# A change to a kernel

A Trainium2 kernel in Tile. Each change is traced through the code before it is run; then its result is given, and at the end why.

## The inputs

From the reference program:

~~~python
D_MODEL = 1024
BATCH = 1
SEQ = 512
DEPTH = 2
DEC_BATCH = 1
DEC_SEQ = 256
PAST_LEN = 128
D_MIX = D_MODEL
N_GROUPS = 4
W_GROUP = D_MIX // N_GROUPS
H_A = 4
NOPE_A = 64
ROPE_A = 32
V_A = W_GROUP // H_A
Q_LORA = 192
KV_LORA = 128
H_B = 4
DK_B = 32
DV_B = W_GROUP // H_B
W_C = W_GROUP
H_C = 4
BW_C = W_C // H_C
CONV_W = 4
CONV_PAD_L = CONV_W // 2
LRU_C = 8.0
H_D = 4
KV_H_D = 2
HD_D = W_GROUP // H_D
GRID_W = 64
ROPE_THETA = 500000.0
ROPE_FRAC = 4
MLA_ROPE_THETA = 10000.0
AXIAL_THETA = 10000.0
Q_BLOCK = 128
EPS = 1e-6
IN_SIZES = (Q_LORA, KV_LORA, ROPE_A, W_GROUP,
            H_B * 2 * DK_B, H_B * 2 * DK_B, H_B * DV_B, W_GROUP,
            W_C, W_GROUP,
            H_D * HD_D, KV_H_D * HD_D, KV_H_D * HD_D, W_GROUP)
N_IN = sum(IN_SIZES)
kernel_name = 'hybrid_hymba_encoder_two_groups'
~~~

The reference program's inputs, by name, type and shape:

~~~text
x_prompt: float32 [1, 512, 1024]
x_sample: float32 [1, 256, 1024]
c_prompt: float32 [1, 1024]
c_sample: float32 [1, 1024]
ada_w: float32 [2, 1024, 3072]
ada_b: float32 [2, 3072]
norm_g: float32 [2, 1024]
w_in: float32 [2, 1024, 2912]
mla_q_norm: float32 [2, 192]
mla_w_uq: float32 [2, 192, 384]
mla_kv_norm: float32 [2, 128]
mla_w_ukv: float32 [2, 128, 512]
diff_lambda: float32 [2, 4, 32]
diff_subln: float32 [2, 64]
lru_conv_w: float32 [2, 4, 256]
lru_conv_b: float32 [2, 256]
lru_wa: float32 [2, 2, 4, 64, 64]
lru_ba: float32 [2, 2, 256]
lru_wx: float32 [2, 2, 4, 64, 64]
lru_bx: float32 [2, 2, 256]
lru_lambda: float32 [2, 2, 256]
gqa_q_norm: float32 [2, 64]
gqa_k_norm: float32 [2, 64]
w_out: float32 [2, 1024, 1024]
final_norm: float32 [1024]
~~~

## The kernel

This version passes the check below. Parts that the changes do not touch are left out, as marked.

~~~python
import math
from contextlib import ExitStack
import numpy as np
import concourse.bass as bass
import concourse.tile as tile
from concourse import mybir
from concourse._compat import with_exitstack
F32 = mybir.dt.float32
F32R = mybir.dt.float32r
I32 = mybir.dt.int32
BF16 = mybir.dt.bfloat16
AF = mybir.ActivationFunctionType
ALU = mybir.AluOpType
AX = mybir.AxisListType
P = 128
D = 1024
KC = 8
T = 768
NT = 6
DEPTH = 2
EPS = 1e-6
GRP = ((0, 512), (512, 256))
GTILES = ((0, 1, 2, 3), (4, 5))
POS = (0, 1, 2, 3, 0, 1)
ROT_A = ["acc", "s", "acc", "s", "tr", "tr"]
WO_ORD = ((1, 0), (0, 1), (1, 1))
F_C = 2.0
ROT_B = ["acc", "s", "acc", "s", "tr", "tr"]
START = (("x", 0), ("w", 0), ("w", 2), ("x", 1), ("w", 1), ("w", 3), ("a",), ("a",), ("h", 0, 0), ("a",), ("a",), ("h", 0, 1), ("h", 1, 0), ("h", 1, 1))
ROT_C = ["acc", "s", "acc", "s", "tr", "tr"]
GO_D, GO_A, GO_B = (0, 1), (0, 1), (0, 1)
KORD = (4, 5, 6, 7, 0, 1, 2, 3)
F_D, F_A, F_B = 1.5, .4, 1.2
MIX_A, MIX_B = (3,), (0, 2, 1)
TCH = (("qd", 256), ("kdvd", 288), ("vb", 256), ("qb", 256), ("kb", 256), ("a", 320))
OFF = {}
_o = 0
for _n, _s in (("qa", 192), ("kva", 128), ("kra", 32), ("ga", 256), ("qb", 256), ("kb", 256),
               ("vb", 256), ("gb", 256), ("xc", 256), ("gc", 256), ("qd", 256), ("kd", 128),
               ("vd", 128), ("gd", 256)):
    OFF[_n] = (_o, _s)
    _o += _s
PR_NG, PR_SH, PR_SC, PR_CW, PR_CB, PR_BA, PR_BX, PR_LAM, PR_QN, PR_KN, PR_N = (
    0, 8, 16, 24, 32, 34, 38, 42, 46, 48, 49)
BR_GQ, BR_DL, BR_SUB, BR_N = 0, 256, 384, 448
@with_exitstack
def body(ctx, tc, I, O, dbg=None):
    nc = tc.nc
    dbg = dbg or {}
    pool = ctx.enter_context(tc.tile_pool(name="sb", bufs=1))
    ppool = ctx.enter_context(tc.tile_pool(name="ps", bufs=2, space=bass.MemoryType.PSUM))
    dpool = ctx.enter_context(tc.tile_pool(name="dr", bufs=1, space=bass.MemoryType.DRAM))
    BUFS = {"ws": 4, "wh": 5, "wl": 5, "b": 34, "a": 32, "p": 6, "pth": 3, "ptl": 3, "rot": 2,
            "ob": 2, "tmp": 2, "t1": 4}
    cnt = [0]
    def sb(shape, dt=F32, tag=None, bufs=None):
        cnt[0] += 1
        nm = f"{tag or 'c'}_{cnt[0]}"
        tag = tag or nm
        return pool.tile(list(shape), dt, name=nm, tag=tag, bufs=bufs or BUFS.get(tag, 1))
    PBUFS = {"acc": 2, "s": 2, "tr": 3, "pv": 1}
    rot_acc = ["acc"]
    def ps(tag):
        cnt[0] += 1
        if tag == "acc":
            rot_acc.append(rot_acc.pop(0))
            tag = rot_acc[-1]
        return ppool.tile([P, 512], F32, name=f"{tag}_{cnt[0]}", tag=tag, bufs=PBUFS[tag])
    def gt(g, dt=F32R):
        n = GRP[g][1]
        return sb([P, n], dt, tag="ba"[g])
    def act(out, in_, f=AF.Copy, **kw):
        return nc.scalar.activation(out, in_, f, **kw)
    V = nc.vector
    G = nc.gpsimd
    ident = sb([P, P])
    nc.sync.dma_start(ident, I["ident"])
    c8 = sb([P, 2, 4, 8])
    nc.sync.dma_start(c8, I["rope8"])
    c32 = sb([P, 2, 4, 32])
    nc.sync.dma_start(c32, I["rope32"])
    bones = sb([P, 2])
    nc.sync.dma_start(bones, I["bones"])
    cT = sb([P, KC, 2])
    nc.sync.dma_start(cT, I["cT"])
# ... lines 86 to 93 left out
    Z = sb([P, 512])
    G.memset(Z, 0.0)
    xd = dpool.tile([T, D], F32, name="xd", tag="xd")
    gd = dpool.tile([2 * DEPTH, D], F32, name="gd", tag="gd")
    def rsqrt(ss, n, scale):
# ... lines 99 to 106 left out
        for _ in range(3):
            V.scalar_tensor_tensor(t, y, -0.5, y, op0=ALU.mult, op1=ALU.mult)
            V.tensor_tensor(t, t, v, op=ALU.mult)
            V.scalar_tensor_tensor(y, t, 1.5, y, op0=ALU.add, op1=ALU.mult)
        return y
    def split_w(w, shape, th="wh", tl="wl", eng=None):
        hi = sb(shape, F32R, tag=th) if isinstance(th, str) else th
        act(hi, w)
        lo = sb(shape, F32R, tag=tl) if isinstance(tl, str) else tl
        (eng or G).tensor_tensor(lo, w, hi.bitcast(F32), op=ALU.subtract)
        return hi, lo
    def ada_load(l, j, k, tag):
        w = sb([P, 512], tag=tag)
        nc.sync.dma_start(w, I["ada"][l, j, :, k * 512:(k + 1) * 512])
        return w
    def ada_chunk(l, j, evac, deep):
        acc = ps("acc")
        for k in range(KC):
            w = deep[j][k] if deep else ada_load(l, j, k, "ws")
            hi, lo = split_w(w, [P, 512], eng=V if k % 2 else G)
            nc.tensor.matmul(acc[:4], cs[:, k], hi, start=(k == 0), stop=False)
            nc.tensor.matmul(acc[:4], cs[:, k], lo, start=False, stop=(k == KC - 1))
        evac(acc)
    def ada_affine(l, PR, A, B, deep=None):
        for j in (0, 2, 1, 3):
            def evac(acc):
                row = sb([4, 512], tag="tmp")
                V.tensor_copy(row, acc[:4])
                tr = ps("tr")
                for i in range(4):
                    nc.tensor.matmul(tr[:, 2 * i:2 * i + 2], row[:, i * P:(i + 1) * P], sum4, start=True, stop=True)
                src = tr[:, :8].rearrange("p (k g) -> p k g", g=2)
                ks = slice((j % 2) * 4, (j % 2) * 4 + 4)
                if j < 2:
                    b = PR[:, PR_SH:PR_SH + 8][:, ks].unsqueeze(2).to_broadcast([P, 4, 2])
                    V.tensor_tensor(B[:, ks], src, b, op=ALU.add)
                else:
                    b = PR[:, PR_SC:PR_SC + 8][:, ks].unsqueeze(2).to_broadcast([P, 4, 2])
                    g = PR[:, PR_NG:PR_NG + 8][:, ks].unsqueeze(2).to_broadcast([P, 4, 2])
                    V.tensor_tensor(A[:, ks], src, b, op=ALU.add)
                    V.tensor_scalar(A[:, ks], A[:, ks], 1.0, None, op0=ALU.add)
                    V.tensor_tensor(A[:, ks], A[:, ks], g, op=ALU.mult)
            ada_chunk(l, j, evac, deep)
            yield
    def ada_gate(l):
        for j in range(2):
            c = slice(j * 512, (j + 1) * 512)
            def evac(acc):
                b2 = sb([2, 512], tag="t5")
                nc.sync.dma_start(b2, I["adabg"][l, :, c].to_broadcast([2, 512]))
                row = sb([4, 512], tag="tmp")
                V.tensor_copy(row, acc[:4])
                rows = ps("acc")
                nc.tensor.matmul(rows[:2], sum4, row, start=True, stop=True)
                V.tensor_tensor(b2, rows[:2], b2, op=ALU.add)
                nc.sync.dma_start(gd[2 * l:2 * l + 2, c], b2)
            ada_chunk(l, 4 + j, evac, None)
            yield
    def load_split(src, n, kg, ncol, tl="wl", th="wh"):
        his, los = [], []
        for q in range(n):
            w = sb([P, kg, ncol], tag="ws")
            nc.sync.dma_start(w, src(q))
            hi, lo = split_w(w, [P, kg, ncol], th, tl)
            his.append(hi)
            los.append(lo)
        return his, los
    def mm3(out, sh, sl, mh, ml, first, last):
        nc.tensor.matmul(out, sh, mh, start=first, stop=False)
        nc.tensor.matmul(out, sh, ml, start=False, stop=False)
        nc.tensor.matmul(out, sl, mh, start=False, stop=last)
    def dump(name, t):
        if name in dbg:
            nc.sync.dma_start(dbg[name], t)
    def norm_stats(xs):
        ss = sb([P, 2], tag="ss", bufs=4)
        for i, x in enumerate(xs):
            junk = sb([P, 512], BF16, tag="tmp")
            act(junk, x, AF.Square, accum_out=ss[:, i:i + 1])
        G.tensor_tensor(ss[:, 0:1], ss[:, 0:1], ss[:, 1:2], op=ALU.add)
        return rsqrt(ss[:, 0:1], 1, 1.0 / D)
    def modulate(g, xns, A, B, h, ks=range(KC)):
        t0, n = GRP[g]
        for k in ks:
            tr = ps("tr")
            for i, xn in enumerate(xns):
                nc.tensor.transpose(tr[:, i * P:(i + 1) * P], xn[k // 4][:, (k % 4) * P:(k % 4 + 1) * P], ident)
            f = sb([P, 512], tag="tmp")
            act(f[:, :n], tr[:, :n], AF.Identity, scale=A[:, k, g:g + 1], bias=B[:, k, g:g + 1])
            hi, lo = gt(g), gt(g)
            V.tensor_copy(hi, f[:, :n])
            V.tensor_tensor(lo, f[:, :n], hi.bitcast(F32), op=ALU.subtract)
            h[0].append(hi)
            h[1].append(lo)
    def params(l):
        PR = sb([P, PR_N], tag="PR", bufs=2)
        nc.sync.dma_start(PR, I["PR"][l])
        return PR
    PR = params(0)
    A, B = (sb([P, KC, 2], tag="ada" + c, bufs=2) for c in "AB")
    deep = {}
    ada0 = ada_affine(0, PR, A, B, deep)
    xn0 = []
    def first_norm(tiles):
        for tt in tiles:
            x = sb([P, D], tag="p")
            nc.sync.dma_start(x, I["x"][tt * P:(tt + 1) * P, :])
            x = [x[:, :512], x[:, 512:]]
            r = norm_stats(x)
            for xh in x:
                V.tensor_scalar(xh, xh, r, None, op0=ALU.mult)
            xn0.append(x)
    H = [([], []) for _ in range(2)]
    for step in START:
# ... lines 221 to 229 left out
    for l in range(DEPTH):
        if l:
            PR = PRn
        BR = sb([P, BR_N], tag="tmp")
        nc.sync.dma_start(BR, I["BR"][l])
        raw = sb([P, 2, 4, 64], tag="rot")
        nc.sync.dma_start(raw, I["rope64"])
        Ct = sb([P, 4, 2, 64], tag="ptl")
        St = sb([P, 4, 2, 64], tag="ptl")
        for qk in range(2):
            for i, dst in enumerate((Ct, St)):
# ... lines 241 to 252 left out
        subS = sb([P, 2, P], tag="subS")
# ... lines 254 to 258 left out
        def token_chunk(ci, evac):
# ... lines 260 to 264 left out
            for tt in range(NT):
                acc = ps("acc")
                g = 0 if tt < 4 else 1
                s = slice(tt * P - GRP[g][0], (tt + 1) * P - GRP[g][0])
                hh, hl = H[g]
                for k in range(KC):
# ... lines 271 to 274 left out
        def feat_tile(m, evac):
            his, los = load_split(
                lambda q: I["wf"][l, m, :, q * 512:(q + 1) * 512].rearrange("p (k c) -> p k c", k=4), 2, 4, P)
            for g, (t0, n) in enumerate(GRP):
                acc = ps("acc")
                hh, hl = H[g]
                for k in range(KC):
                    mm3(acc[:, :n], his[k // 4][:, k % 4], los[k // 4][:, k % 4], hh[k], hl[k], k == 0, k == KC - 1)
                evac(g, t0, n, acc)
                yield
        def split_evac(hi, lo, src, scale=None):
            if scale is None:
                act(hi, src)
                V.tensor_tensor(lo, src, hi.bitcast(F32), op=ALU.subtract)
            else:
                act(hi, src, AF.Copy, scale=scale)
                V.scalar_tensor_tensor(lo, src, scale, hi.bitcast(F32), op0=ALU.mult, op1=ALU.subtract)
        og = [[None] * KC for _ in range(2)]
        def gate_in(k, g):
            return og[g][k]
        def gates(br):
            for m in range(2):
                def evac(g, t0, n, acc):
                    t = sb([P, 512], tag="tmp")
                    act(t[:, :n], acc[:, :n], AF.Tanh, scale=0.5)
                    d = gate_in(2 * br + m, g)
                    if d is None:
                        d = og[g][2 * br + m] = gt(g, F32)
                        V.scalar_tensor_tensor(d, t[:, :n], 1.0, acc[:, :n], op0=ALU.add, op1=ALU.mult)
                    else:
                        V.scalar_tensor_tensor(t[:, :n], t[:, :n], 1.0, acc[:, :n], op0=ALU.add, op1=ALU.mult)
                        V.tensor_tensor(d, d, t[:, :n], op=ALU.mult)
                yield from feat_tile(2 + 2 * br + m, evac)
        def gate_mul(br, m, g, o, f=ALU.mult):
            n = GRP[g][1]
            k = 2 * br + m
            dump(f"o{l}_{br}_{m}_{g}", o[:, :n])
            if og[g][k] is None:
                og[g][k] = o
            else:
                V.tensor_tensor(og[g][k], og[g][k], o[:, :n], op=ALU.mult)
        def softmax(scores, g, h2):
            n = GRP[g][1]
            pt = sb([P, 2, n], tag="p")
            mx = sb([P, 2], tag="mx", bufs=4)
# ... lines 320 to 334 left out
            V.reciprocal(den, den)
            return pt, den
        def transpose_pv(Ps, g, vt, done):
            t0, n = GRP[g]
            nk = n // P
            pv = ps("pv")
            for kt in range(nk):
                tr = ps("tr")
                for qt in range(nk):
                    nc.tensor.transpose(tr[:, qt * P:(qt + 1) * P],
                                        Ps[qt // 2][:, qt % 2, kt * P:(kt + 1) * P], ident)
                ph = sb([P, 512], F32R, tag="pth")
                pl = sb([P, 512], F32R, tag="ptl")
                split_evac(ph[:, :n], pl[:, :n], tr[:, :n])
                v = vt[g][:, kt]
# ... lines 350 to 356 left out
        def o_evac(o, j, pv, n):
            dst = o[64 * j:64 * j + 64, :n]
            act(dst, pv[64:128, :n])
            V.tensor_tensor(dst, pv[:64, :n], dst, op=ALU.add)
        pipe = []
        def push(job):
            pipe.append(job)
            if job:
                job["stacks"]()
            if len(pipe) > 1 and pipe[-2]:
                pipe[-2]["soft"]()
            if len(pipe) > 2:
                j = pipe.pop(0)
                if j:
                    j["pv"]()
        def flush():
            push(None)
            push(None)
            pipe.clear()
        def plain_job(stacks, scores, vt, j, g, o, after):
            n = GRP[g][1]
            st = {}
            def soft():
                st["P"] = []
                for h2 in range(n // 256):
                    pt, den = softmax(lambda out, qt: scores(out, qt, *st["qk"]), g, h2)
                    for i in range(2):
                        if i:
                            act(pt[:, i], pt[:, i], AF.Copy, scale=den[:, i:i + 1])
                        else:
                            V.tensor_scalar(pt[:, i], pt[:, i], den[:, i:i + 1], None, op0=ALU.mult)
                    st["P"].append(pt)
            def pv():
                transpose_pv(st["P"], g, vt, lambda pv: o_evac(o, j, pv, n))
                after()
            return {"stacks": lambda: st.__setitem__("qk", stacks()), "soft": soft, "pv": pv, "w": n // 256}
        def v_tiles(nh):
            return [[gt(g).rearrange("p (t d) -> p t d", d=P) for g in range(2)] for _ in range(nh)]
        def v_split(Vs, tt, src):
            g, i0 = (0, tt) if tt < 4 else (1, tt - 4)
            for i, vt in enumerate(Vs):
                split_evac(vt[g][:, i0, 0:64], vt[g][:, i0, 64:128], src[:, 64 * i:64 * i + 64])
        def transposed(src, g, rows=P):
            tr = ps("tr")
            for i, tt in enumerate(GTILES[g]):
                nc.tensor.transpose(tr[:rows, i * P:(i + 1) * P], src(tt), ident)
            return tr
        def gqa():
            qr = sb([P, NT, 256], tag="rot")
            kr = sb([P, NT, 256], tag="rot")
            ssq = sb([P, NT, 4], tag="ssq")
            ssk = sb([P, NT, 2], tag="ssk")
            Vs = v_tiles(2)
            def rope64(dst, z, ss, tt, qk, nh):
                z3 = z.rearrange("p (h d) -> p h d", h=nh)
                zs = z.rearrange("p (h r d) -> p h r d", r=2, d=32)[:, :, ::-1, :]
                sq = sb([P, 256], tag="t1")
                act(sq[:, :nh * 64], z, AF.Square)
                V.tensor_reduce(ss, sq[:, :nh * 64].rearrange("p (h d) -> p h d", h=nh), axis=AX.X, op=ALU.add)
                ct = Ct[:, POS[tt], qk].unsqueeze(1).to_broadcast([P, nh, 64])
                st = St[:, POS[tt], qk].rearrange("p (r d) -> p r d", r=2).unsqueeze(1).to_broadcast([P, nh, 2, 32])
                a = sb([P, 256], tag="t1")
                V.tensor_tensor(a[:, :nh * 64].rearrange("p (h d) -> p h d", h=nh), z3, ct, op=ALU.mult)
                b = sb([P, 256], tag="t1")
                V.tensor_tensor(b[:, :nh * 64].rearrange("p (h r d) -> p h r d", r=2, d=32), zs, st, op=ALU.mult)
                V.tensor_tensor(dst, a[:, :nh * 64], b[:, :nh * 64], op=ALU.add)
            def evac_q(tt, acc):
                rope64(qr[:, tt], acc[:, :256], ssq[:, tt], tt, 0, 4)
            def evac_k(tt, acc):
                rope64(kr[:, tt, :128], acc[:, :128], ssk[:, tt], tt, 1, 2)
                v_split(Vs, tt, acc[:, 128:256])
                z = acc[:, 256:288]
                a = sb([P, 32], tag="t2", bufs=2)
                V.tensor_tensor(a, z, c32[:, 0, POS[tt]], op=ALU.mult)
                b = sb([P, 32], tag="t2", bufs=2)
                V.tensor_tensor(b.rearrange("p (r d) -> p r d", r=2), z.rearrange("p (r d) -> p r d", r=2)[:, ::-1],
                                c32[:, 1, POS[tt]].rearrange("p (r d) -> p r d", r=2), op=ALU.mult)
                V.tensor_tensor(kpe[:, tt], a, b, op=ALU.add)
# ... lines 435 to 439 left out
                q3 = qr[:, tt].rearrange("p (h d) -> p h d", h=4)
                V.tensor_tensor(q3, q3, rq[:, tt * 4:tt * 4 + 4].unsqueeze(2).to_broadcast([P, 4, 64]), op=ALU.mult)
                k3 = kr[:, tt].rearrange("p (h e d) -> p h e d", h=2, e=2)
                kn = sb([P, 128], tag="t1")
                V.tensor_tensor(kn.rearrange("p (h d) -> p h d", h=2),
                                kr[:, tt, :128].rearrange("p (h d) -> p h d", h=2),
                                rk[:, tt * 2:tt * 2 + 2].unsqueeze(2).to_broadcast([P, 2, 64]), op=ALU.mult)
                V.tensor_copy(k3, kn.rearrange("p (h d) -> p h d", h=2).unsqueeze(2).to_broadcast([P, 2, 2, 64]))
            yield
            st = {}
            for g in GO_D:
                n = GRP[g][1]
                for p in range(2):
                    tr = transposed(lambda tt: kr[:, tt, p * P:(p + 1) * P], g)
                    kh, kl = gt(g), gt(g)
                    split_evac(kh[:, :n], kl[:, :n], tr[:, :n], -64 ** -0.5)
                    tr = transposed(lambda tt: qr[:, tt, p * P:(p + 1) * P], g)
                    Q = [gt(g), gt(g)]
                    for j, q in enumerate(Q):
                        split_evac(q[:64, :n], q[64:, :n], tr[64 * j:64 * j + 64, :n])
                    st[g, p] = kh, kl, Q
            def scores(out, qt, q, kh, kl):
                s = q[:, qt * P:(qt + 1) * P]
                nc.tensor.matmul(out, s, kh, start=True, stop=False)
                nc.tensor.matmul(out, s, kl, start=False, stop=True)
            def attn():
                for g in GO_D:
                    for p in range(2):
                        kh, kl, Q = st[g, p]
                        o = gt(g, F32)
                        for j, q in enumerate(Q):
                            yield plain_job(lambda q=q, kh=kh, kl=kl: (q, kh, kl), scores, Vs[p], j, g, o,
                                            lambda g=g, p=p, j=j, o=o: gate_mul(3, p, g, o) if j else None)
            jobs["d"] = attn
        def diff():
            Vs = v_tiles(4)
            def evac_v(tt, acc):
                v_split(Vs, tt, acc)
            yield from token_chunk(2, evac_v)
            qr = sb([P, NT, 256], tag="rot")
            kr = sb([P, NT, 256], tag="rot")
            def mk(dst):
                def evac(tt, acc):
                    act(dst[:, tt], acc[:, :256])
                    z = acc[:, :256].rearrange("p (s d) -> p s d", s=8)[:, :, 0:8]
                    zs = acc[:, :256].rearrange("p (s r d) -> p s r d", s=8, d=4)[:, :, 0:2, :][:, :, ::-1, :]
                    a = sb([P, 8, 8], tag="t3", bufs=2)
                    V.tensor_tensor(a, z, c8[:, 0, POS[tt]].unsqueeze(1).to_broadcast([P, 8, 8]), op=ALU.mult)
                    b = sb([P, 8, 8], tag="t3", bufs=2)
                    V.tensor_tensor(b.rearrange("p s (r d) -> p s r d", r=2), zs,
                                    c8[:, 1, POS[tt]].rearrange("p (r d) -> p r d", r=2).unsqueeze(1).to_broadcast(
                                        [P, 8, 2, 4]), op=ALU.mult)
                    V.tensor_tensor(dst[:, tt].rearrange("p (s d) -> p s d", s=8)[:, :, 0:8], a, b, op=ALU.add)
                return evac
            yield from token_chunk(3, mk(qr))
            yield from token_chunk(4, mk(kr))
            def stacks(cp, s, g):
                n = GRP[g][1]
                sl = slice(32 * s, 32 * s + 32)
                q, k = gt(g), gt(g)
                for i, src in enumerate((cp[0], cp[0], cp[1])):
                    nc.sync.dma_start(q[32 * i:32 * i + 32, :n].bitcast(F32), src[sl, :n].bitcast(F32))
                for i, src in enumerate((cp[2], cp[3], cp[2])):
                    nc.sync.dma_start(k[32 * i:32 * i + 32, :n].bitcast(F32), src[sl, :n].bitcast(F32))
                return q, k
            def job(g, cp, half, j, o, after):
                n = GRP[g][1]
                st = {}
                def soft():
                    st["P"] = []
                    for h2 in range(n // 256):
                        (p1, d1), (p2, d2) = [softmax(
                            lambda out, qt: nc.tensor.matmul(out, q[:96, qt * P:(qt + 1) * P], k[:96], start=True,
                                                             stop=True), g, h2) for q, k in st["qk"]]
                        V.tensor_scalar(d2, d2, nlam, None, op0=ALU.mult)
                        for i in range(2):
                            act(p1[:, i], p1[:, i], AF.Copy, scale=d1[:, i:i + 1])
                            V.scalar_tensor_tensor(p1[:, i], p2[:, i], d2[:, i:i + 1], p1[:, i],
                                                   op0=ALU.mult, op1=ALU.add)
                        st["P"].append(p1)
                def pv():
                    transpose_pv(st["P"], g, Vs[2 * half + j], lambda pv: o_evac(o, j, pv, n))
                    after()
                return {"stacks": lambda: st.__setitem__("qk", [stacks(cp(), 2 * j + i, g) for i in range(2)]),
                        "soft": soft, "pv": pv, "w": n // 256}
            def attn():
                for g in GO_B:
                    n = GRP[g][1]
                    os_ = [gt(g, F32) for _ in range(2)]
                    for half in range(2):
                        box = []
                        def cp(half=half, box=box, g=g, n=n):
                            if not box:
                                for src, scale in ((qr, None), (kr, -32 ** -0.5)):
                                    tr = transposed(lambda tt: src[:, tt, half * P:(half + 1) * P], g)
                                    box.extend([gt(g), gt(g)])
                                    split_evac(box[-2], box[-1], tr[:, :n], scale)
                            return box
                        for j in range(2):
                            yield job(g, cp, half, j, os_[half], lambda g=g, os_=os_, last=(half and j): post(g, os_) if last else None)
            def post(g, os_):
                t0, n = GRP[g]
                nt = n // P
                ss = ps("tr")
                for m in range(2):
                    sq = sb([P, 512], tag="tmp")
                    act(sq[:, :n], os_[m][:, :n], AF.Square)
                    for i in range(nt):
                        c = i * 4 + 2 * m
                        nc.tensor.matmul(ss[:, c:c + 2], sq[:, i * P:(i + 1) * P], bones, start=True, stop=True)
# ... lines 550 to 552 left out
                tr = ps("tr")
                for i in range(nt):
                    nc.tensor.transpose(tr[:4, i * P:(i + 1) * P], r[:, i * 4:i * 4 + 4], ident)
                act(Z[:4, :n], tr[:4, :n])
                for m in range(2):
                    gate_mul(1, m, g, os_[m])
                for m in range(2):
                    bc = ps("tr")
                    nc.tensor.matmul(bc[:, :n], subS[:, m], Z[:, :n], start=True, stop=True)
                    d = og[g][2 + m]
                    V.tensor_tensor(d[:, :n], bc[:, :n], d[:, :n], op=ALU.mult)
                posted.append(g)
            jobs["b"] = attn
        def mla():
            lat = [[gt(g) for _ in range(6)] for g in range(2)]
            def evac(tt, acc):
                g = 0 if tt < 4 else 1
                qh, ql, (ch, cl) = lat[g][0:2], lat[g][2:4], lat[g][4:6]
                ss = sb([P, 2], tag="ssa", bufs=2)
                j = sb([P, 256], tag="t1")
                act(j[:, :192], acc[:, :192], AF.Square, accum_out=ss[:, 0:1])
                act(j[:, :128], acc[:, 192:320], AF.Square, accum_out=ss[:, 1:2])
                V.tensor_scalar(ss[:, 0:1], ss[:, 0:1], 128.0 / 192.0, None, op0=ALU.mult)
                r = rsqrt(ss, 2, 1.0 / 128)
                zq = sb([P, 256], tag="t1")
                V.tensor_scalar(zq[:, :192], acc[:, :192], r[:, 0:1], None, op0=ALU.mult)
                zk = sb([P, 256], tag="t1")
                V.tensor_scalar(zk[:, :128], acc[:, 192:320], r[:, 1:2], None, op0=ALU.mult)
                tr = ps("tr")
                nc.tensor.transpose(tr[:96, 0:128], zq[:, 0:96], ident)
                nc.tensor.transpose(tr[:96, 128:256], zq[:, 96:192], ident)
                nc.tensor.transpose(tr[:, 256:384], zk[:, :128], ident)
                s = slice(tt * P - GRP[g][0], (tt + 1) * P - GRP[g][0])
                for i in range(2):
                    gq = PR[:96, PR_QN + i:PR_QN + i + 1]
                    act(qh[i][:96, s], tr[:96, i * P:(i + 1) * P], AF.Copy, scale=gq)
                    V.scalar_tensor_tensor(ql[i][:96, s], tr[:96, i * P:(i + 1) * P], gq,
                                           qh[i][:96, s].bitcast(F32), op0=ALU.mult, op1=ALU.subtract)
                gk = PR[:, PR_KN:PR_KN + 1]
                act(ch[:, s], tr[:, 256:384], AF.Copy, scale=gk)
                V.scalar_tensor_tensor(cl[:, s], tr[:, 256:384], gk, ch[:, s].bitcast(F32),
                                       op0=ALU.mult, op1=ALU.subtract)
            yield from token_chunk(5, evac)
            wuqh, wuql = load_split(lambda q: I["wuq"][l, :, q:q + 1, :], 2, 1, 384)
            wkvh, wkvl = load_split(lambda q: I["wukv"][l].unsqueeze(1), 1, 1, 512, "kvl", "kvh")
            qr = [sb([P, NT, 192], tag="rot") for _ in range(2)]
            Vs = v_tiles(4)
            for g, tiles in enumerate(GTILES):
                qh, ql, (ch, cl) = lat[g][0:2], lat[g][2:4], lat[g][4:6]
                for ti, tt in enumerate(tiles):
                    s = slice(ti * P, (ti + 1) * P)
                    acc = ps("acc")
                    mm3(acc[:, :256], ch[:, s], cl[:, s], wkvh[0][:, 0, 256:], wkvl[0][:, 0, 256:], True, True)
                    v_split(Vs, tt, acc)
                    acc = ps("acc")
                    for i in range(2):
                        mm3(acc[:, :384], qh[i][:96, s], ql[i][:96, s], wuqh[i][:96, 0], wuql[i][:96, 0],
                            i == 0, i == 1)
                    for i in range(2):
                        z = acc[:, i * 192:(i + 1) * 192]
                        act(qr[i][:, tt], z)
                        z3 = z.rearrange("p (h d) -> p h d", h=2)[:, :, 64:96]
                        a = sb([P, 2, 32], tag="t4", bufs=2)
                        V.tensor_tensor(a, z3, c32[:, 0, POS[tt]].unsqueeze(1).to_broadcast([P, 2, 32]), op=ALU.mult)
                        b = sb([P, 2, 32], tag="t4", bufs=2)
                        V.tensor_tensor(b.rearrange("p h (r d) -> p h r d", r=2),
                                        z3.rearrange("p h (r d) -> p h r d", r=2)[:, :, ::-1, :],
                                        c32[:, 1, POS[tt]].rearrange("p (r d) -> p r d", r=2).unsqueeze(1).to_broadcast(
                                            [P, 2, 2, 16]), op=ALU.mult)
                        V.tensor_tensor(qr[i][:, tt].rearrange("p (h d) -> p h d", h=2)[:, :, 64:96], a, b, op=ALU.add)
                    yield
            def keys(g, p, kp):
                n = GRP[g][1]
                ch, cl = lat[g][4:6]
                acc = ps("tr")
                mm3(acc[:, :n], wkvh[0][:, 0, p * P:(p + 1) * P], wkvl[0][:, 0, p * P:(p + 1) * P], ch, cl, True, True)
                K = []
                for j in range(2):
                    kh, kl = gt(g), gt(g)
                    split_evac(kh[:64], kl[:64], acc[64 * j:64 * j + 64, :n], -96 ** -0.5)
                    nc.sync.dma_start(kh[64:96].bitcast(F32), kp[:32].bitcast(F32))
                    nc.sync.dma_start(kl[64:96].bitcast(F32), kp[32:64].bitcast(F32))
                    K.append((kh, kl))
                return K
            def scores(out, qt, qh, ql, kh, kl):
                s = slice(qt * P, (qt + 1) * P)
                mm3(out, qh[:96, s], ql[:96, s], kh[:96], kl[:96], True, True)
            def attn():
                for g in GO_A:
                    n = GRP[g][1]
                    kp = []
                    for p in range(2):
                        o = gt(g, F32)
                        K = []
                        def stacks(j, g=g, p=p, K=K, kp=kp, n=n):
                            if not kp:
                                tr = transposed(lambda tt: kpe[:, tt], g, 32)
                                kp.append(gt(g))
                                split_evac(kp[0][:32], kp[0][32:64], tr[:32, :n], -96 ** -0.5)
                            if not K:
                                K.extend(keys(g, p, kp[0]))
                            qh, ql = gt(g), gt(g)
                            tr = transposed(lambda tt: qr[p][:, tt, j * 96:(j + 1) * 96], g, 96)
                            split_evac(qh[:96], ql[:96], tr[:96, :n])
                            return (qh, ql) + K[j]
                        for j in range(2):
                            yield plain_job(lambda j=j, f=stacks: f(j), scores, Vs[2 * p + j], j, g, o,
                                            lambda g=g, p=p, j=j, o=o: gate_mul(0, p, g, o) if j else None)
            jobs["a"] = attn
        def rglru():
            wm = [sb([P, 4, P], tag="pth") for _ in range(2)]
            for i in range(2):
                nc.sync.dma_start(wm[i], I["wlru"][l, :, 4 * i:4 * i + 4])
            lam = PR[:, PR_LAM:PR_LAM + 4]
            ab = sb([P, 4], tag="sp1")
            V.tensor_scalar(ab, lam, -1.0, None, op0=ALU.mult)
# ... lines 669 to 679 left out
            V.memset(pl, 1.0 / 17)
            for k in range(15, 0, -2):
                V.tensor_tensor(pl, pl, s2, op=ALU.mult)
                V.tensor_scalar(pl, pl, 1.0 / k, None, op0=ALU.add)
            V.tensor_tensor(pl, pl, s, op=ALU.mult)
            nm = sb([P, 4], tag="sp7")
            V.tensor_scalar(nm, lam, -1.0, 0.0, op0=ALU.mult, op1=ALU.max)
            V.scalar_tensor_tensor(pl, pl, 2.0, nm, op0=ALU.mult, op1=ALU.add)
            c4 = sb([P, 4], tag="sp8")
            V.tensor_scalar(c4, pl, -4.0, None, op0=ALU.mult)
            c2 = sb([P, 4], tag="sp9")
            V.tensor_scalar(c2, pl, -2.0, None, op0=ALU.mult)
            hb = sb([P, 8], tag="hb")
            V.tensor_scalar(hb, PR[:, PR_BA:PR_BA + 8], 0.5, None, op0=ALU.mult)
            for ct in range(2):
                xvs = [gt(g, F32) for g in range(2)]
                def evac(g, t0, n, acc):
                    xp = sb([P, n + 3], tag="tmp")
                    G.memset(xp[:, :2], 0.0)
                    G.memset(xp[:, 2 + n:3 + n], 0.0)
                    act(xp[:, 2:2 + n], acc[:, :n])
                    xv = xvs[g]
                    cw = PR[:, PR_CW + 4 * ct:PR_CW + 4 * ct + 4]
                    V.tensor_scalar(xv, xp[:, :n], cw[:, 0:1], PR[:, PR_CB + ct:PR_CB + ct + 1],
                                    op0=ALU.mult, op1=ALU.add)
                    for j in range(1, 4):
                        V.scalar_tensor_tensor(xv, xp[:, j:j + n], cw[:, j:j + 1], xv, op0=ALU.mult, op1=ALU.add)
                yield from feat_tile(ct, evac)
                mid = []
                for g, (t0, n) in enumerate(GRP):
                    xv = xvs[g]
                    r_, i_, E = (sb([P, 2, n], tag="p") for _ in range(3))
                    for d in range(2):
# ... lines 713 to 717 left out
                        c = d * 2 + ct
                        act(E[:, d], r_[:, d], AF.Exp, scale=c4[:, c:c + 1], bias=c4[:, c:c + 1])
                        ins = act(r_[:, d], r_[:, d], AF.Tanh, scale=c2[:, c:c + 1], bias=c2[:, c:c + 1])
                    V.scalar_tensor_tensor(r_, E, 1.0, r_, op0=ALU.add, op1=ALU.mult)
                    V.tensor_scalar(E, r_, 1.0, None, op0=ALU.add)
                    V.scalar_tensor_tensor(r_, r_, 2.0, r_, op0=ALU.add, op1=ALU.mult)
                    V.scalar_tensor_tensor(i_, i_, 1.0, xv.unsqueeze(1).to_broadcast([P, 2, n]),
                                           op0=ALU.add, op1=ALU.mult)
                    mid.append((i_, E, r_))
                with tc.issue_after(ins.ins):
                    for _, _, u in mid:
                        act(u, u, AF.Sqrt, scale=-1.0)
                for g, (t0, n) in enumerate(GRP):
                    i_, E, u = mid[g]
                    hs = gt(g, F32)
                    V.tensor_tensor(i_, i_, u, op=ALU.mult)
                    V.tensor_tensor_scan(hs, E[:, 0], i_[:, 0], 0.0, ALU.mult, ALU.add)
                    V.tensor_tensor_scan(i_[:, 0, ::-1], E[:, 1, ::-1], i_[:, 1, ::-1], 0.0, ALU.mult, ALU.add)
                    V.tensor_tensor(hs, hs, i_[:, 0], op=ALU.add)
                    gate_mul(2, ct, g, hs)
        O2 = [[None] * KC for _ in range(2)]
        def split_o(br, g):
            f = 0.25 if br == 2 else 0.5
            for k in (2 * br, 2 * br + 1):
                hi, lo, o = gt(g), gt(g), og[g][k]
                act(hi, o, AF.Copy, scale=f)
                V.scalar_tensor_tensor(lo, o, f, hi.bitcast(F32), op0=ALU.mult, op1=ALU.subtract)
                O2[g][k] = hi, lo
                yield
        W = {}
        def w_half(hf, slots):
            for k, (tl, th) in zip(KORD, slots):
                w = sb([P, 512], tag="ws")
                nc.sync.dma_start(w, I["wo"][l, hf, :, k * 512:(k + 1) * 512])
                W[hf, k] = split_w(w, [P, 512], th, tl)
                yield
        kpe = sb([P, NT, 32], tag="kpe")
        jobs = {}
        posted = []
        def chain(*gens):
            for g in gens:
                yield from g
        def take(gen, n=10 ** 6):
            for _ in range(n):
                if next(gen, 0) == 0:
                    break
        def weave(js, fill, per):
            due = 0.0
            for j in js:
                push(j)
                due += per * j["w"]
                while due >= 1:
                    due -= 1
                    next(fill, None)
# ... lines 772 to 779 left out
        if l + 1 < DEPTH:
            PRn = params(l + 1)
            A, B = (sb([P, KC, 2], tag="ada" + c, bufs=2) for c in "AB")
            ada.append(ada_affine(l + 1, PRn, A, B))
        ada = chain(*ada, ada_gate(l))
        def mixed(brs):
            for br in brs:
                gen = gates(br)
                while True:
                    n = 0
# ... lines 790 to 816 left out
        def w_out(g, hf):
# ... lines 818 to 820 left out
            for ti, tt in enumerate(GTILES[g]):
                if g == ga and hf == 0:
                    x = sb([P, 512], tag="b")
                else:
                    if ti % 2 == 0:
                        pair = sb([P, 2, 512], tag="p")
                    x = pair[:, ti % 2]
                xs[tt][hf] = x
                nc.sync.dma_start(x, xsrc[tt * P:(tt + 1) * P, c])
# ... lines 830 to 836 left out
                if hf:
                    r = norm_stats(xs[tt])
                    for i, xh in enumerate(xs[tt]):
                        ch = slice(i * 512, (i + 1) * 512)
                        if last:
                            V.scalar_tensor_tensor(xh, xh, r, fn[i], op0=ALU.mult, op1=ALU.mult)
                            nc.sync.dma_start(O["y"][tt * P:(tt + 1) * P, ch], xh)
                        else:
                            nc.sync.dma_start(xd[tt * P:(tt + 1) * P, ch], xh)
                            act(xh, xh, AF.Copy, scale=r)
                yield
            if hf and not last:
                modulate(g, [xs[tt] for tt in GTILES[g]], A, B, Hn[g])
        ga, gb = GO_B
        def rest():
            while ga not in posted:
                yield
            yield from split_o(1, ga)
            yield from w_out(ga, 0)
        w0 = w_half(0, [("wl", "wh")] * 4 + [("b", "b")] * 4)
        fill = chain(mixed(MIX_B), ada, split_o(2, ga), split_o(3, ga), split_o(0, ga), w0,
                     split_o(2, gb), split_o(3, gb), split_o(0, gb), rest())
# ... lines 859 to 863 left out
        take(split_o(1, gb))
        big = [sb([P, 3, 512], F32R, tag="rot") for _ in range(2)]
        take(w_half(1, [("b", "b")] * 2 + [(big[0][:, i], big[1][:, i]) for i in range(3)] + [("pth", "ptl")] * 3))
        if last:
            fnt = sb([P, D], tag="p")
# ... lines 869 to 875 left out
        H = Hn
def _rope_tab(half, theta, pos):
    e = (np.arange(half, dtype=np.float32) / np.float32(half)).astype(np.float64)
    inv = np.power(np.float64(theta), -e).astype(np.float32)
    ang = (np.asarray(pos, np.float32)[:, None] * inv[None, :]).astype(np.float32).astype(np.float64)
    return np.cos(ang).astype(np.float32), np.sin(ang).astype(np.float32)
def _tok(a):
    return a.reshape(4, P, -1).transpose(1, 0, 2)
_PERM64 = np.concatenate([np.arange(0, 16), np.arange(32, 48), np.arange(16, 32), np.arange(48, 64)])
def _layout(inp):
# ... lines 886 to 913 left out
    PR = np.zeros((DEPTH, P, PR_N), np.float32)
# ... lines 915 to 925 left out
    BR = np.zeros((DEPTH, BR_N), np.float32)
# ... lines 927 to 935 left out
    def cols(n):
        o, s = OFF[n]
        c = np.arange(o, o + s)
        if n in ("qd", "kd"):
            c = c.reshape(-1, 64)[:, _PERM64].ravel()
        return c
    tc_cols = [cols("qd"), np.concatenate([cols("kd"), cols("vd"), cols("kra")]), cols("vb"), cols("qb"), cols("kb"),
               np.concatenate([cols("qa"), cols("kva")])]
# ... lines 944 to 951 left out
    out["wukv"] = np.concatenate([kv[..., :64].reshape(DEPTH, P, 256), kv[..., 64:].reshape(DEPTH, P, 256)], 2)
    wl = np.zeros((DEPTH, P, 8, P), np.float32)
    for gi, n in enumerate(("lru_wa", "lru_wx")):
        for d in range(2):
            for h in range(4):
                o = 64 * (h % 2)
                wl[:, o:o + 64, gi * 4 + d * 2 + h // 2, o:o + 64] = f[n][:, d, h]
    out["wlru"] = wl
    wo = f["w_out"]
    out["wo"] = wo.reshape(DEPTH, KC, P, 2, 512).transpose(0, 3, 2, 1, 4).reshape(DEPTH, 2, P, KC * 512)
    out["fn"] = np.repeat(f["final_norm"][None], P, axis=0)
    return {k: np.ascontiguousarray(v) for k, v in out.items()}
def kernel(**inputs):
    import concourse.bacc as bacc
# ... lines 966 to 968 left out
    I = {n: nc.dram_tensor(n, a.shape, mybir.dt.from_np(a.dtype), kind="ExternalInput").ap()
         for n, a in arrays.items()}
    O = {"y": nc.dram_tensor("y", (T, D), F32, kind="ExternalOutput").ap()}
# ... lines 972 to 974 left out
    y = r.results[0]["y"]
    return (y[None, :512], y[None, 512:])
~~~

## The check

Each version is built for the chip and then run in the instruction-level simulator with its race detector on. The run must end, and the outputs must be finite and agree with the reference within bounds. A version can fail by a data race, a semaphore race, a deadlock, NaN or inf, wrong values, a read of memory that it has not written, or a refusal by the build. The simulator fills memory that was never written with NaN and refuses most reads of bytes that still belong to an earlier tile. Tile gives a tile its slot at its first write; tiles of one tag take their slots in the order in which the code first writes them, while other ready work may be reordered; a deadlock over slots is found when the kernel is built. The race detector takes semaphore waits and drains, with what follows from them, as order. Queue order serves between TensorE's matmuls and transposes, except in the row-tile case below; on another engine it does not order a compute instruction's write after an earlier compute instruction's read, whatever the distance. It also counts as data races, when nothing orders them, two engines on one PSUM bank and 32-partition quadrant, reads included; two matmuls from different row tiles of one tiling mode into one bank and quadrant; and two Pool instructions in which different Q7 cores both read or both write the same 16 partitions, the cores being counted from each operand's start partition. A wait on an engine's compute instruction covers its earlier compute instructions. Most reads of SBUF or PSUM bytes last written under another tensor's name are refused, padding included.

## Change 1, to the kernel above

~~~diff
--- before.py
+++ after.py
@@ -50,7 +50,7 @@
     pool = ctx.enter_context(tc.tile_pool(name="sb", bufs=1))
     ppool = ctx.enter_context(tc.tile_pool(name="ps", bufs=2, space=bass.MemoryType.PSUM))
     dpool = ctx.enter_context(tc.tile_pool(name="dr", bufs=1, space=bass.MemoryType.DRAM))
-    BUFS = {"ws": 4, "wh": 5, "wl": 5, "b": 34, "a": 32, "p": 6, "pth": 3, "ptl": 3, "rot": 2,
+    BUFS = {"ws": 4, "wh": 6, "wl": 6, "b": 46, "p": 6, "pth": 3, "ptl": 3, "rot": 2,
             "ob": 2, "tmp": 2, "t1": 4}
     cnt = [0]
     def sb(shape, dt=F32, tag=None, bufs=None):
@@ -66,9 +66,16 @@
             rot_acc.append(rot_acc.pop(0))
             tag = rot_acc[-1]
         return ppool.tile([P, 512], F32, name=f"{tag}_{cnt[0]}", tag=tag, bufs=PBUFS[tag])
-    def gt(g, dt=F32R):
-        n = GRP[g][1]
-        return sb([P, n], dt, tag="ba"[g])
+    def gt(g, box, dt=F32R):
+        if g == 0:
+            return sb([P, 512], dt, tag="b")
+        if not box:
+            t = sb([P, 2, 256], dt, tag="b")
+            box.extend([t[:, 1], t[:, 0]])
+        return box.pop()
+    def pair(g):
+        box = []
+        return gt(g, box), gt(g, box)
     def act(out, in_, f=AF.Copy, **kw):
         return nc.scalar.activation(out, in_, f, **kw)
     V = nc.vector
@@ -193,7 +200,7 @@
                 nc.tensor.transpose(tr[:, i * P:(i + 1) * P], xn[k // 4][:, (k % 4) * P:(k % 4 + 1) * P], ident)
             f = sb([P, 512], tag="tmp")
             act(f[:, :n], tr[:, :n], AF.Identity, scale=A[:, k, g:g + 1], bias=B[:, k, g:g + 1])
-            hi, lo = gt(g), gt(g)
+            hi, lo = pair(g)
             V.tensor_copy(hi, f[:, :n])
             V.tensor_tensor(lo, f[:, :n], hi.bitcast(F32), op=ALU.subtract)
             h[0].append(hi)
@@ -293,13 +300,14 @@
         def gate_in(k, g):
             return og[g][k]
         def gates(br):
+            boxes = [], []
             for m in range(2):
                 def evac(g, t0, n, acc):
                     t = sb([P, 512], tag="tmp")
                     act(t[:, :n], acc[:, :n], AF.Tanh, scale=0.5)
                     d = gate_in(2 * br + m, g)
                     if d is None:
-                        d = og[g][2 * br + m] = gt(g, F32)
+                        d = og[g][2 * br + m] = gt(g, boxes[g], F32)
                         V.scalar_tensor_tensor(d, t[:, :n], 1.0, acc[:, :n], op0=ALU.add, op1=ALU.mult)
                     else:
                         V.scalar_tensor_tensor(t[:, :n], t[:, :n], 1.0, acc[:, :n], op0=ALU.add, op1=ALU.mult)
@@ -391,7 +399,8 @@
                 after()
             return {"stacks": lambda: st.__setitem__("qk", stacks()), "soft": soft, "pv": pv, "w": n // 256}
         def v_tiles(nh):
-            return [[gt(g).rearrange("p (t d) -> p t d", d=P) for g in range(2)] for _ in range(nh)]
+            boxes = [], []
+            return [[gt(g, boxes[g]).rearrange("p (t d) -> p t d", d=P) for g in range(2)] for _ in range(nh)]
         def v_split(Vs, tt, src):
             g, i0 = (0, tt) if tt < 4 else (1, tt - 4)
             for i, vt in enumerate(Vs):
@@ -451,10 +460,10 @@
                 n = GRP[g][1]
                 for p in range(2):
                     tr = transposed(lambda tt: kr[:, tt, p * P:(p + 1) * P], g)
-                    kh, kl = gt(g), gt(g)
+                    kh, kl = pair(g)
                     split_evac(kh[:, :n], kl[:, :n], tr[:, :n], -64 ** -0.5)
                     tr = transposed(lambda tt: qr[:, tt, p * P:(p + 1) * P], g)
-                    Q = [gt(g), gt(g)]
+                    Q = pair(g)
                     for j, q in enumerate(Q):
                         split_evac(q[:64, :n], q[64:, :n], tr[64 * j:64 * j + 64, :n])
                     st[g, p] = kh, kl, Q
@@ -464,9 +473,10 @@
                 nc.tensor.matmul(out, s, kl, start=False, stop=True)
             def attn():
                 for g in GO_D:
+                    box = []
                     for p in range(2):
                         kh, kl, Q = st[g, p]
-                        o = gt(g, F32)
+                        o = gt(g, box, F32)
                         for j, q in enumerate(Q):
                             yield plain_job(lambda q=q, kh=kh, kl=kl: (q, kh, kl), scores, Vs[p], j, g, o,
                                             lambda g=g, p=p, j=j, o=o: gate_mul(3, p, g, o) if j else None)
@@ -496,7 +506,7 @@
             def stacks(cp, s, g):
                 n = GRP[g][1]
                 sl = slice(32 * s, 32 * s + 32)
-                q, k = gt(g), gt(g)
+                q, k = pair(g)
                 for i, src in enumerate((cp[0], cp[0], cp[1])):
                     nc.sync.dma_start(q[32 * i:32 * i + 32, :n].bitcast(F32), src[sl, :n].bitcast(F32))
                 for i, src in enumerate((cp[2], cp[3], cp[2])):
@@ -525,14 +535,15 @@
             def attn():
                 for g in GO_B:
                     n = GRP[g][1]
-                    os_ = [gt(g, F32) for _ in range(2)]
+                    box2 = []
+                    os_ = [gt(g, box2, F32) for _ in range(2)]
                     for half in range(2):
                         box = []
                         def cp(half=half, box=box, g=g, n=n):
                             if not box:
                                 for src, scale in ((qr, None), (kr, -32 ** -0.5)):
                                     tr = transposed(lambda tt: src[:, tt, half * P:(half + 1) * P], g)
-                                    box.extend([gt(g), gt(g)])
+                                    box.extend(pair(g))
                                     split_evac(box[-2], box[-1], tr[:, :n], scale)
                             return box
                         for j in range(2):
@@ -564,10 +575,10 @@
                 posted.append(g)
             jobs["b"] = attn
         def mla():
-            lat = [[gt(g) for _ in range(6)] for g in range(2)]
+            lat = [pair(g) + pair(g) + pair(g) for g in range(2)]
             def evac(tt, acc):
                 g = 0 if tt < 4 else 1
-                qh, ql, (ch, cl) = lat[g][0:2], lat[g][2:4], lat[g][4:6]
+                qh, ql, (ch, cl) = lat[g][0:4:2], lat[g][1:4:2], lat[g][4:6]
                 ss = sb([P, 2], tag="ssa", bufs=2)
                 j = sb([P, 256], tag="t1")
                 act(j[:, :192], acc[:, :192], AF.Square, accum_out=ss[:, 0:1])
@@ -598,7 +609,7 @@
             qr = [sb([P, NT, 192], tag="rot") for _ in range(2)]
             Vs = v_tiles(4)
             for g, tiles in enumerate(GTILES):
-                qh, ql, (ch, cl) = lat[g][0:2], lat[g][2:4], lat[g][4:6]
+                qh, ql, (ch, cl) = lat[g][0:4:2], lat[g][1:4:2], lat[g][4:6]
                 for ti, tt in enumerate(tiles):
                     s = slice(ti * P, (ti + 1) * P)
                     acc = ps("acc")
@@ -628,7 +639,7 @@
                 mm3(acc[:, :n], wkvh[0][:, 0, p * P:(p + 1) * P], wkvl[0][:, 0, p * P:(p + 1) * P], ch, cl, True, True)
                 K = []
                 for j in range(2):
-                    kh, kl = gt(g), gt(g)
+                    kh, kl = pair(g)
                     split_evac(kh[:64], kl[:64], acc[64 * j:64 * j + 64, :n], -96 ** -0.5)
                     nc.sync.dma_start(kh[64:96].bitcast(F32), kp[:32].bitcast(F32))
                     nc.sync.dma_start(kl[64:96].bitcast(F32), kp[32:64].bitcast(F32))
@@ -640,18 +651,18 @@
             def attn():
                 for g in GO_A:
                     n = GRP[g][1]
-                    kp = []
+                    kp, box = [], []
                     for p in range(2):
-                        o = gt(g, F32)
+                        o = gt(g, box, F32)
                         K = []
                         def stacks(j, g=g, p=p, K=K, kp=kp, n=n):
                             if not kp:
                                 tr = transposed(lambda tt: kpe[:, tt], g, 32)
-                                kp.append(gt(g))
+                                kp.append(gt(g, []))
                                 split_evac(kp[0][:32], kp[0][32:64], tr[:32, :n], -96 ** -0.5)
                             if not K:
                                 K.extend(keys(g, p, kp[0]))
-                            qh, ql = gt(g), gt(g)
+                            qh, ql = pair(g)
                             tr = transposed(lambda tt: qr[p][:, tt, j * 96:(j + 1) * 96], g, 96)
                             split_evac(qh[:96], ql[:96], tr[:96, :n])
                             return (qh, ql) + K[j]
@@ -691,8 +702,9 @@
             V.tensor_scalar(c2, pl, -2.0, None, op0=ALU.mult)
             hb = sb([P, 8], tag="hb")
             V.tensor_scalar(hb, PR[:, PR_BA:PR_BA + 8], 0.5, None, op0=ALU.mult)
+            hbox = [], []
             for ct in range(2):
-                xvs = [gt(g, F32) for g in range(2)]
+                xvs = [gt(g, [], F32) for g in range(2)]
                 def evac(g, t0, n, acc):
                     xp = sb([P, n + 3], tag="tmp")
                     G.memset(xp[:, :2], 0.0)
@@ -729,7 +741,7 @@
                         act(u, u, AF.Sqrt, scale=-1.0)
                 for g, (t0, n) in enumerate(GRP):
                     i_, E, u = mid[g]
-                    hs = gt(g, F32)
+                    hs = gt(g, hbox[g], F32)
                     V.tensor_tensor(i_, i_, u, op=ALU.mult)
                     V.tensor_tensor_scan(hs, E[:, 0], i_[:, 0], 0.0, ALU.mult, ALU.add)
                     V.tensor_tensor_scan(i_[:, 0, ::-1], E[:, 1, ::-1], i_[:, 1, ::-1], 0.0, ALU.mult, ALU.add)
@@ -739,7 +751,7 @@
         def split_o(br, g):
             f = 0.25 if br == 2 else 0.5
             for k in (2 * br, 2 * br + 1):
-                hi, lo, o = gt(g), gt(g), og[g][k]
+                hi, lo, o = *pair(g), og[g][k]
                 act(hi, o, AF.Copy, scale=f)
                 V.scalar_tensor_tensor(lo, o, f, hi.bitcast(F32), op0=ALU.mult, op1=ALU.subtract)
                 O2[g][k] = hi, lo
~~~

### Trace

1. The hunks in order, without judgement.
 - `BUFS`: tag `"a"` (32 slots of 1 KiB a partition) goes. `"b"` rises from 34 to 46 slots of 2 KiB, and `"wh"` and `"wl"` from 5 to 6.
 - `gt`/`pair`: group 0 takes one `"b"` tile. Group 1 takes half of a `[P, 2, 256]` `"b"` tile, out of a box.
 - `modulate`, gqa K and Q, diff `stacks` and `cp`, mla `keys` and q, `split_o`: two `gt` calls become `pair(g)`.
 - `gates`, `v_tiles`, the three `attn` outputs and rglru `hs`: a box per group.
 - mla `lat`: three pairs, sliced `[0:4:2]` and `[1:4:2]`.
 - `kp` and `xvs`: `gt(g, [])`, so half a tile stays unused in group 1.

2. Space. Removed: 32 × 1 KiB. Added: 12 × 2 KiB for `"b"` and, at 512 fp32 a row, 2 KiB each for `"wh"` and `"wl"`. That is 24 + 4 − 32 = −4 KiB, so the pool shrinks and no refusal for space arises here.

3. Does the box hand out each half once? `box.extend([t[:, 1], t[:, 0]])` then `box.pop()` gives `t[:, 0]`, then `t[:, 1]`, then a new tile. For `v_tiles(4)` in group 1 that is two tiles with four disjoint halves. No two values share bytes.

4. Is the name `pair` hidden anywhere? `w_out` assigns `pair = sb([P, 2, 512], tag="p")`, which is local to `w_out`. `modulate` and the other callers resolve to the function in `body`, and no printed line rebinds it there.

5. `lat[g]` is (p0a, p0b, p1a, p1b, p2a, p2b). `[0:4:2]` gives p0a and p1a for `qh`, `[1:4:2]` gives p0b and p1b for `ql`, and `[4:6]` gives `ch, cl`. Writer and reader use the same slices, so hi and lo stay matched.

6. Unwritten bytes: the second half of a group 1 `xvs` or `kp` tile is never written. Readers name only `xv` or `kp[0]`, each a view of `t[:, 0]`, and stay within 256 columns. `keys` writes rows 0 to 63 and copies rows 64 to 95 by DMA; `scores` reads `[:96]`. This suspicion closes on those slices.

7. Slots are the remaining question, since two tags became one. Resident `H`: group 0 has 8 × 2 = 16 tiles and group 1 has 8 pair tiles, 24 in all. That leaves 22 of 46.

8. gqa holds `Vs` 2 + 1 = 3 and K/Q 8 + 4 = 12, which makes 39. If mla's chunk is woven here (those lines are left out), `lat[0]` adds 6, giving 45, and `lat[1]` wants 3 more. Could that close a cycle? Softmax of the first two d jobs needs no `"b"` slot and frees both Q tiles, `kh` and `kl` of one p, so four slots return before `o` is needed. No cycle follows from this phase.

9. Start of the diff jobs, group 0 (`GO_B = (0, 1)`). `fill` begins with `mixed(MIX_B)`, the gates of branches 0, 2 and 1, and each `feat_tile` reads all of `H`. So all 24 `H` tiles are still live at the first push.
 - Diff `Vs`, read only at `pv`: 4 + 2 = 6, sum 30.
 - `og` of branch 3: 2 + 1 = 3, sum 33.
 - `og` of branch 0: 2 + 1 = 3, sum 36.
 - `og` of branch 2, from `gate_mul(2, ct, g, hs)`: 2 + 1 = 3, sum 39. The call of `rglru` is on a left-out line. `split_o(2, ga)` sits in the same `fill` with no `rglru` before it, so the printed lines suggest it ran earlier, though `mixed` is partly hidden.

10. `push(job0)` calls `stacks`. First `cp()` writes four tiles by `box.extend(pair(g))` twice: 43. Then `stacks(cp(), 2 * j + i, g)` for i = 0 and 1 writes q, k, q, k: 44, 45, 46, and the last k wants slot 47. There are 46.

11. Can anything release a slot before that k?
 - The `cp` tiles are read again by job1's `stacks`, later in the same tag order.
 - The first q, k pair is read in both h2 trips of `soft`, as n // 256 = 2. Trip 0 also needs the second pair. If the scores use tag `"s"` (the `softmax` lines are left out), its tiles are first written in code order, so trip 1's first pair cannot overtake trip 0's second pair.
 - `Vs` waits for `pv`, after `soft`.
 - `H` waits for twelve gate trips. The last four, of branch 1, are evacuated into diff outputs or new `"b"` tiles, which come behind that k.
 - Unfinished mla jobs can still complete, but their outputs are already counted and stay.

12. The old counts give a comparison. Tag `"b"` held 16 + 4 + 2 + 2 + 2 + 4 + 4 = 34 at this point, exactly its 34. Group 1 runs one h2 trip, so its first q, k pair can be released before the second is written: 16 + 4 + 2 + 2 + 2 + 4 + 2 = 32, exactly the old `"a"`. In the merged tag, group 0's 34 meets group 1's standing 8 + 2 + 1 + 1 + 1 = 13 at the same moment, and 34 + 13 = 47.

13. Tail: `O2` for group 1 (8), four W tiles, four x tiles and 16 of `Hn[0]` come to 32. That fits once the old `H` is gone.

14. Weighing. Names, halves, slices and space all close. The one place that stays open is the slot count at the first diff job: 47 wanted of 46, with each release behind the blocked write. It rests on `rglru` having run earlier and on the left-out `softmax` tags, so it is likely rather than certain. The forecast is a slot deadlock found when the kernel is built.

Verdict before the run: it deadlocks (chance of passing: 41 in 100).

### Result

The version deadlocked.

~~~text
DeadlockException: Deadlock detected!
Tile subS_1682_6707 (needed by I-6708, InstDMACopy from kernel.py::261) is waiting for a slot of tag 'subS' of pool 'sb' (bufs=1); all of that tag's slots are held by subS_232_711.
Tile b_1053_4317 (needed by I-4321, InstDMACopy from kernel.py::513) is waiting for a slot of tag 'b' of pool 'sb' (bufs=46); all of that tag's slots are held by b_1010_4068, b_1045_4295, b_1046_4296, b_1048_4304, b_1049_4305, b_1050_4308, b_1051_4309, b_1052_4316, b_133_432, b_134_433, b_137_443, b_138_444, b_141_454, b_142_455, b_145_465, b_146_466, b_187_592, b_188_593, b_191_603, b_192_604, b_195_614, b_196_615, b_199_625, b_200_626, b_203_634, b_206_642, b_209_650, b_212_658, b_215_666, b_218_674, b_221_682, b_224_690, b_359_1345, b_451_1771, b_551_2142, b_617_2357, b_667_2533, b_754_2836 [cut]
Tile t5_2199_8820 (needed by I-8821, InstDMACopy from kernel.py::163) is waiting for a slot of tag 't5' of pool 'sb' (bufs=1); all of that tag's slots are held by t5_1378_5484.
Tile wh_1492_5907 (needed by I-5908, InstActivation from kernel.py::80) is waiting for a slot of tag 'wh' of pool 'sb' (bufs=6); all of that tag's slots are held by wh_1382_5494, wh_1385_5500, wh_1414_5636, wh_1417_5642, wh_1486_5895, wh_1489_5901.
Tile ws_1503_5929 (needed by I-5930, InstDMACopy from kernel.py::763) is waiting for a slot of tag 'ws' of pool 'sb' (bufs=4); all of that tag's slots are held by ws_1491_5905, ws_1494_5911, ws_1497_5917, ws_1500_5923.
If the tiles on a line above must be live at the same time, raise bufs= for their tag or give some of them another tag.
  line 984, in kernel: with tile.TileContext(nc) as tc:
~~~

## Trying a fix

Steps 9 to 11 found it. `b_1053`, wanted at line 513, is step 10's last `k`, the 47th tile against `bufs=46`; `b_1045` to `b_1052` include the `cp` tiles and earlier `q`, `k`. The list is cut. The merged tag needs at least 47 slots; 48 keeps the old space.

~~~diff
--- before.py
+++ after.py
@@ -51,5 +51,5 @@
     ppool = ctx.enter_context(tc.tile_pool(name="ps", bufs=2, space=bass.MemoryType.PSUM))
     dpool = ctx.enter_context(tc.tile_pool(name="dr", bufs=1, space=bass.MemoryType.DRAM))
-    BUFS = {"ws": 4, "wh": 6, "wl": 6, "b": 46, "p": 6, "pth": 3, "ptl": 3, "rot": 2,
+    BUFS = {"ws": 4, "wh": 6, "wl": 6, "b": 48, "p": 6, "pth": 3, "ptl": 3, "rot": 2,
             "ob": 2, "tmp": 2, "t1": 4}
     cnt = [0]
~~~

With 48 slots the last `k` is written, `soft` can run, and its `q`, `k` slots return. The 48th admits the output of `pv` for job 0 beside job 2's 47 tiles. Two more tiles take 4 KiB, exactly what step 2 found freed, so space should fit. The risk is a later peak, near the change to group 1 jobs, where left-out tags and fill order decide; counts there show releases in time. Chance of passing: 85 in 100.

The patched version was refused by the build.

~~~text
ValueError: Not enough space for pool "sb" with 208.34375 kb per partition, max_allocated=0 in MemoryType.SB. There was 207.8740234375 kb per partition left
  Pool allocated at kernel.py:50
  line 985, in kernel: body(tc, I, O)
~~~

### A second try, on top of the first

The run judges only the size of the first try: the build stopped at space, so the slot fault was not tested again. The pool asks for 208.34375 KiB a partition and 207.8740234375 are left, 0.47 too many. `"b": 48` adds two tiles of 2 KiB to 46. Step 2's saving of 4 KiB was too high: it took `"wh"` and `"wl"` tiles as 2 KiB, but a tag takes its largest tile, and a token chunk is up to 320 columns wide, likely 2.5 KiB for two row blocks on left-out lines. The change then saves only 3 KiB. One tile fewer gives 206.34 KiB, which fits. The diff count needs 47 at its first job, so 47 satisfies both limits and keeps `"wh"` and `"wl"` at 6.

~~~diff
--- before.py
+++ after.py
@@ -51,5 +51,5 @@
     ppool = ctx.enter_context(tc.tile_pool(name="ps", bufs=2, space=bass.MemoryType.PSUM))
     dpool = ctx.enter_context(tc.tile_pool(name="dr", bufs=1, space=bass.MemoryType.DRAM))
-    BUFS = {"ws": 4, "wh": 6, "wl": 6, "b": 48, "p": 6, "pth": 3, "ptl": 3, "rot": 2,
+    BUFS = {"ws": 4, "wh": 6, "wl": 6, "b": 47, "p": 6, "pth": 3, "ptl": 3, "rot": 2,
             "ob": 2, "tmp": 2, "t1": 4}
     cnt = [0]
~~~

Space closes with 1.5 KiB over. The first diff job fills all 47 slots and can then run `soft`. Job 2's later output waits for the first `q`, `k` pair, as with the old 34; job 3's last `k` takes a slot of `cp[0]` or `cp[1]` after their last read. Group 1 jobs wait for `soft` of job 3, which six `"p"` tiles allow. No slot is spare, so left-out lines remain the risk. Chance of passing: 80 in 100.

The patched version passed the check.

The run confirms that 47 slots close the cycle and fit the pool; the patched version was not run on a chip. The patch cures the fault for the check and keeps the change whole, leaving no spare slot at the first diff job. The stated 2.5 KiB tile rests on left-out lines. "Job 2's later output" is job 0's: `push` runs its `pv` after job 2's `stacks`. An own tag for `stacks` tiles is another place, untested.

## Why change 1 failed

The rule that decides the case comes from the check's text: tiles of one tag are first written in code order. A blocked first write therefore has to be freed by accesses that can finish without any later tile of that tag.

Before the change, two tags protected these lines. Group 0 met its peak of 34 in `"b"`, while group 1's standing tiles lay in `"a"`, so neither drew on the other's slots.

The first try met a second limit, space. A tag's slots are all as large as its largest tile. The kernel before the change fitted, while 48 slots of `"b"` did not, so the change had freed less than 4 KiB a partition.

On a chip. The build stops while the instructions are being ordered, so no program exists and nothing reaches a chip.

The trace in hindsight. Steps 9 to 12 decided it and their count holds: "the last k wants slot 47", and the patched version passes with exactly 47. Step 9 inferred the place of `rglru`, and step 11 the gate trips and score tags, from partly left-out lines; the passing run fits those inferences without proving each. Step 2's "−4 KiB" was too large a saving, as the refusal of 48 slots shows, though its conclusion that 46 fits was right. The pass settles the doubts about the mla phase in step 8, about names, halves and unwritten bytes in steps 3 to 6, and about the tail.

To carry over. When two Tile tags are merged, add the peak of one group to what the other group holds at that same moment, in first-write order, and check whether any release can come before the last write of that peak. Before adding slots, size each tag by its largest tile.
